# A change to a kernel

A Trainium2 kernel in Tile. Each change is traced through the code before it is run; then its result is given, and at the end why.

## The inputs

From the reference program:

~~~python
D_MODEL = 1024
BATCH = 1
SEQ = 512
DEPTH = 1
N_HEADS = 16
HEAD_DIM = 64
N_KV = 4
GROUP = N_HEADS // N_KV
ROPE_DIM = HEAD_DIM // 4
ROPE_THETA = 500000.0
CMP_BLOCK = 32
CMP_STRIDE = 16
CMP_HIDDEN = 4 * HEAD_DIM
SEL_BLOCK = 64
SEL_TOPK = 16
WINDOW = 512
Q_BLOCK = 128
CONV_DIM = D_MODEL
CONV_WIDTH = 31
D_FF = ((8 * D_MODEL // 3 + 255) // 256) * 256
EPS = 1e-6
kernel_name = "hybrid_nsa_conformer_gated_block"
SPLIT_SIZES = [N_HEADS * HEAD_DIM] + [N_KV * HEAD_DIM] * 6 + [3 * N_HEADS, CONV_DIM, CONV_DIM, D_MODEL, D_MODEL]
IN_COLS = sum(SPLIT_SIZES)
_first_inputs = setup_inputs
_narrow_inputs = setup_inputs
~~~

The reference program's inputs, by name, type and shape:

~~~text
x: float32 [1, 512, 1024]
positions: int32 [1, 512]
norm_mix_g: float32 [1024]
w_in: float32 [1024, 6704]
cmp_k_pos: float32 [32, 64]
cmp_k_w1: float32 [2048, 256]
cmp_k_w2: float32 [256, 64]
cmp_v_pos: float32 [32, 64]
cmp_v_w1: float32 [2048, 256]
cmp_v_w2: float32 [256, 64]
conv_w: float32 [31, 1, 1024]
conv_b: float32 [1024]
conv_norm_g: float32 [1024]
conv_norm_b: float32 [1024]
w_conv_out: float32 [1024, 1024]
b_conv_out: float32 [1024]
w_out: float32 [1024, 1024]
norm_ffn_g: float32 [1024]
w_ffn_gate: float32 [1024, 2816]
w_ffn_up: float32 [1024, 2816]
w_ffn_down: float32 [2816, 1024]
norm_final_g: float32 [1024]
~~~

## The kernel

This version passes the check below.

~~~python
import math
from contextlib import ExitStack
import concourse.bass as bass
import concourse.tile as tile
from concourse import mybir
from concourse._compat import with_exitstack
from concourse.masks import make_identity
F32 = mybir.dt.float32
F32R = mybir.dt.float32r
BF = mybir.dt.bfloat16
I32 = mybir.dt.int32
AF = mybir.ActivationFunctionType
OP = mybir.AluOpType
AX = mybir.AxisListType
PSUM = bass.MemoryType.PSUM
D = 1024
S = 512
KT = D // 128
NT = S // 128
DFF = 2816
FT = DFF // 128
TAPS = 31
NCMP = 32
THETA = 500000.0
EPS = 1e-6
NEG = -1e30
TWO_PI = 2.0 * math.pi
C_Q, C_KC, C_VC, C_KS, C_VS, C_KW, C_VW = 0, 1024, 1280, 1536, 1792, 2048, 2304
C_GN, C_UA, C_UB, C_GA, C_GC = 2560, 2608, 3632, 4656, 5680
@with_exitstack
def hybrid_block(
    ctx: ExitStack,
    tc: tile.TileContext,
    x, positions, norm_mix_g, w_in,
    cmp_k_pos, cmp_k_w1, cmp_k_w2, cmp_v_pos, cmp_v_w1, cmp_v_w2,
    conv_w, conv_b, conv_norm_g, conv_norm_b, w_conv_out, b_conv_out,
    w_out, norm_ffn_g, w_ffn_gate, w_ffn_up, w_ffn_down, norm_final_g,
    out,
):
    nc = tc.nc
    x2 = x.rearrange("b s d -> (b s) d")
    o2 = out.rearrange("b s d -> (b s) d")
    cp = ctx.enter_context(tc.tile_pool(name="const", bufs=1))
    wp = ctx.enter_context(tc.tile_pool(name="weights", bufs=3))
    ap = ctx.enter_context(tc.tile_pool(name="acts", bufs=16))
    psum_a = ExitStack()
    ps = psum_a.enter_context(tc.tile_pool(name="ps", bufs=1, space=PSUM))
    bstack = ExitStack()
    bp = bstack.enter_context(tc.tile_pool(name="mid", bufs=16))
    kp = bstack.enter_context(tc.tile_pool(name="keys", bufs=4))
    astack = ExitStack()
    pa = astack.enter_context(tc.tile_pool(name="att", bufs=1))
    def acts(name, dt=F32):
        return ap.tile([128, S], dt, name=name, tag="A")
    def mid(name):
        return bp.tile([128, 544], F32, name=name, tag="B")
    phase = {"early": True, "n": 0, "lo_dve": False}
    def dense(name):
        tag = "dense"
        if phase["early"]:
            phase["n"] += 1
            tag = ("dense", "sc")[phase["n"] % 2]
        return ps.tile([128, 512], F32, name=name, tag=tag, bufs=2 if tag == "dense" else 3)
    def scp(name):
        return ps.tile([128, 512], F32, name=name, tag="sc", bufs=3)
    def trp(name):
        return ps.tile([128, 512], F32, name=name, tag="tr", bufs=2)
    idn = cp.tile([128, 128], F32, name="idn")
    make_identity(nc, idn)
    idb = cp.tile([128, 128], BF, name="idb")
    nc.vector.tensor_copy(idb, idn)
    ones = cp.tile([128, 128], F32, name="ones")
    nc.vector.memset(ones, 1.0 / D)
    half = cp.tile([128, 4], F32, name="half")
    nc.vector.memset(half, -0.5)
    epsc = cp.tile([128, 1], F32, name="epsc")
    nc.vector.memset(epsc, EPS)
    def rstd_of(ss, n):
        r = cp.tile([128, n], F32, name="rstd", tag="rstd", bufs=4)
        nc.vector.tensor_scalar(r, ss, 1.0 / D, EPS, op0=OP.mult, op1=OP.add)
        nc.gpsimd.tensor_tensor(r, r, half[:, :n], op=OP.pow)
        return r
    xt, hs = [], []
    for t in range(NT):
        xx = pa.tile([128, 1056], F32, name=f"x{t}", tag="S4", bufs=4)
        nc.sync.dma_start(xx[:, :D], x2[t * 128:(t + 1) * 128, :])
        xt.append(xx)
    vst = cp.tile([48, 128], F32, name="vst")
    vecs = [norm_mix_g, conv_b, conv_norm_g, conv_norm_b, b_conv_out, norm_ffn_g]
    for i, v in enumerate(vecs):
        nc.scalar.dma_start(vst[8 * i:8 * i + 8, :], v.rearrange("(a p) -> a p", p=128))
    pst = cp.tile([4, 128], I32, name="pst")
    nc.scalar.dma_start(pst, positions.rearrange("b (a p) -> (b a) p", p=128))
    cst = cp.tile([124, 2, 128], F32, name="cst")
    nc.scalar.dma_start(
        cst, conv_w.rearrange("j o (a p) -> (j o a) p", p=128).rearrange("(u r) p -> r u p", r=124))
    pv0 = trp("tvec")
    nc.tensor.transpose(pv0[:, :48], vst, idn[:48, :48])
    vec = cp.tile([128, 6, 8], F32, name="vec")
    nc.vector.tensor_copy(vec.rearrange("p a b -> p (a b)"), pv0[:, :48])
    g_mix, cb, lng, lnb, bco, g_ffn = (vec[:, i, :] for i in range(6))
    for t in range(NT):
        ss = cp.tile([128, 1], F32, name="ss", tag="ss", bufs=4)
        sq = pa.tile([128, D], BF, name="xsq", tag="pt", bufs=5)
        h = xt[t]
        nc.scalar.activation(sq[:, :D], h[:, :D], AF.Square, accum_out=ss)
        r = rstd_of(ss, 1)
        nc.vector.tensor_scalar(h[:, :D], h[:, :D], r, None, op0=OP.mult)
        hs.append(h)
    hT_hi, hT_lo = [], []
    for k in range(KT):
        p = trp(f"hT{k}")
        for t in range(NT):
            nc.tensor.transpose(p[:, t * 128:(t + 1) * 128], hs[t][:, k * 128:(k + 1) * 128], idn)
        hi, lo = acts(f"hThi{k}", F32R), acts(f"hTlo{k}", F32R)
        nc.scalar.activation(hi, p, AF.Copy, scale=g_mix[:, k:k + 1])
        nc.vector.scalar_tensor_tensor(lo, p, g_mix[:, k:k + 1], hi.bitcast(F32),
                                       op0=OP.mult, op1=OP.subtract)
        hT_hi.append(hi)
        hT_lo.append(lo)
    pc0 = trp("tcw")
    for u in range(2):
        nc.tensor.transpose(pc0[:, u * 124:(u + 1) * 124], cst[:, u, :], idn[:124, :124])
    cw = cp.tile([128, TAPS, 8], F32, name="cw")
    nc.vector.tensor_copy(cw.rearrange("p a b -> p (a b)"), pc0[:, :248])
    psf = cp.tile([4, 128], F32, name="psf")
    nc.vector.tensor_copy(psf, pst)
    pp0 = trp("tpos")
    nc.tensor.transpose(pp0[:, :4], psf, idn[:4, :4])
    post = cp.tile([128, NT], F32, name="post")
    nc.vector.tensor_copy(post, pp0[:, :4])
    inv = cp.tile([128, 8], F32, name="inv")
    for i in range(8):
        nc.vector.memset(inv[:, i:i + 1], float(THETA ** (-(2.0 * i) / 16.0)))
    ang = cp.tile([128, NT, 8], F32, name="ang")
    nc.vector.tensor_tensor(ang, post[:, :, None].to_broadcast([128, NT, 8]),
                            inv[:, None, :].to_broadcast([128, NT, 8]), op=OP.mult)
    MAGIC = 12582912.0
    kq = cp.tile([128, NT, 8], F32, name="kq")
    nc.vector.tensor_scalar(kq, ang, 1.0 / TWO_PI, None, op0=OP.mult)
    nc.vector.tensor_scalar(kq, kq, MAGIC, None, op0=OP.add)
    nc.vector.tensor_scalar(kq, kq, MAGIC, None, op0=OP.subtract)
    rest = TWO_PI
    for bits in (7, 15, 24, None):
        if bits is None:
            part = rest
        else:
            q = 2.0 ** (bits - 3)
            part = math.floor(rest * q) / q if bits < 24 else math.floor(rest * 2.0 ** 23) / 2.0 ** 23
        rest -= part
        nc.vector.scalar_tensor_tensor(ang, kq, -part, ang, op0=OP.mult, op1=OP.add)
    nc.vector.tensor_scalar(ang, ang, 3.1415925, -3.1415925, op0=OP.min, op1=OP.max)
    sn = cp.tile([128, NT, 8], F32, name="sn")
    cs = cp.tile([128, NT, 8], F32, name="cs")
    nc.scalar.activation(sn, ang, AF.Sin)
    nc.scalar.activation(cs, ang, AF.Sin, scale=0.5)
    nc.vector.tensor_mul(cs, cs, cs)
    nc.vector.tensor_scalar(cs, cs, -2.0, 1.0, op0=OP.mult, op1=OP.add)
    rope = []
    for j, sc in enumerate((1.0, 0.125)):
        c2 = cp.tile([128, NT, 2, 8], F32, name=f"c2{j}")
        nc.vector.tensor_scalar(c2, cs[:, :, None, :].to_broadcast([128, NT, 2, 8]), sc, None, op0=OP.mult)
        ns = cp.tile([128, NT, 8], F32, name=f"ns{j}")
        nc.vector.tensor_scalar(ns, sn, -sc, None, op0=OP.mult)
        sp = cp.tile([128, NT, 8], F32, name=f"sp{j}")
        nc.vector.tensor_scalar(sp, sn, sc, None, op0=OP.mult)
        rope.append((c2.rearrange("p t a b -> p t (a b)"), ns, sp))
    mdiag = cp.tile([128, 288], BF, name="mdiag")
    nc.gpsimd.memset(mdiag, 0.0)
    for b in range(2):
        v = mdiag[:, 160 * b:160 * b + 128]
        nc.gpsimd.affine_select(out=v, in_=v, pattern=[[-1, 128]], compare_op=OP.is_ge, fill=NEG,
                                base=0, channel_multiplier=1)
    mcmp = []
    for i in range(NT):
        m = mdiag[:, 128:160] if i == 0 else cp.tile([128, NCMP], BF, name=f"mcmp{i}")
        if i:
            nc.gpsimd.memset(m, 0.0)
        nc.gpsimd.affine_select(out=m, in_=m, pattern=[[-16, NCMP]], compare_op=OP.is_ge, fill=NEG,
                                base=128 * i - 31, channel_multiplier=1)
        mcmp.append(m)
    valid = cp.tile([128, 1], F32, name="valid")
    nc.gpsimd.memset(valid, 1.0)
    nc.gpsimd.affine_select(out=valid, in_=valid, pattern=[[0, 1]], compare_op=OP.is_ge, fill=0.0,
                            base=-31, channel_multiplier=1)
    def wload(src, k0, nk, c0, ncol):
        raw = wp.tile([128, 4, 256], F32, name="wr", tag="wr", bufs=3)
        nc.sync.dma_start(raw[:, :nk, :ncol],
                          src[k0 * 128:(k0 + nk) * 128, c0:c0 + ncol].rearrange("(k p) n -> p k n", p=128))
        hi = wp.tile([128, 4, 256], F32R, name="wh", tag="wh")
        lo = wp.tile([128, 4, 256], F32R, name="wl", tag="wl")
        nc.scalar.copy(hi[:, :nk, :ncol], raw[:, :nk, :ncol])
        eng = nc.vector if phase["lo_dve"] else nc.gpsimd
        eng.tensor_sub(lo[:, :nk, :ncol], raw[:, :nk, :ncol], hi[:, :nk, :ncol].bitcast(F32))
        return hi, lo
    def mm3(o, lh, ll, rh, rl, first, last):
        nc.tensor.matmul(o, lh, rh, start=first, stop=False, skip_group_check=True)
        nc.tensor.matmul(o, lh, rl, start=False, stop=False, skip_group_check=True)
        nc.tensor.matmul(o, ll, rh, start=False, stop=last, skip_group_check=True)
    def chan_g(src, c0, act_hi, act_lo, evac, ncol=256):
        nm_ = (ncol + 127) // 128
        p = [dense("pch") for _ in range(nm_)]
        for kh in range(2):
            wh, wl = wload(src, 4 * kh, 4, c0, ncol)
            for m in range(nm_):
                w = min(128, ncol - 128 * m)
                sl = slice(128 * m, 128 * m + w)
                for kk in range(4):
                    k = 4 * kh + kk
                    mm3(p[m][:w, :], wh[:, kk, sl], wl[:, kk, sl], act_hi[k], act_lo[k], k == 0, k == KT - 1)
                if kh:
                    evac(m, p[m])
            yield
    def tok_g(src, c0, act_hi, act_lo, evac, tts=(0, 1, 2, 3)):
        p = [dense("ptk") for _ in range(len(tts) // 2)]
        for kh in range(2):
            wh, wl = wload(src, 4 * kh, 4, c0, 256)
            for n, t in enumerate(tts):
                o = p[n // 2][:, 256 * (n % 2):256 * (n % 2) + 256]
                sl = slice(128 * t, 128 * t + 128)
                for kk in range(4):
                    k = 4 * kh + kk
                    mm3(o, act_hi[k][:, sl], act_lo[k][:, sl], wh[:, kk, :], wl[:, kk, :],
                        k == 0 and n % 2 == 0, k == KT - 1)
                if kh and n % 2:
                    evac(tts[n - 1], p[n // 2].rearrange("p (j c) -> p j c", j=2))
            yield
    def chan(*a, **k):
        for _ in chan_g(*a, **k):
            pass
    def tok(*a, **k):
        for _ in tok_g(*a, **k):
            pass
    zs = []
    for c in range(4):
        sg = []
        def ev_b(m, p):
            s = pa.tile([128, S], F32, name="sig", tag="S2", bufs=2)
            nc.scalar.activation(s, p, AF.Sigmoid)
            sg.append(s)
        def ev_a(m, p):
            z = mid("z")
            nc.vector.memset(z[:, 0:TAPS - 1], 0.0)
            nc.vector.tensor_mul(z[:, TAPS - 1:TAPS - 1 + S], p, sg[m])
            zs.append(z)
        chan(w_in, C_UB + 256 * c, hT_hi, hT_lo, ev_b)
        chan(w_in, C_UA + 256 * c, hT_hi, hT_lo, ev_a)
    gate = cp.tile([128, NT, 48], F32, name="gate")
    def ev_gn(m, p):
        s = pa.tile([128, S], F32, name="gns", tag="S2", bufs=2)
        nc.scalar.activation(s[:64, :], p[:64, :], AF.Sigmoid)
        q = trp("tgn")
        for t in range(NT):
            nc.tensor.transpose(q[:, 64 * t:64 * t + 64], s[:64, 128 * t:128 * t + 128], idn[:64, :64])
        nc.vector.tensor_copy(gate, q[:, :256].rearrange("p (t c) -> p t c", c=64)[:, :, :48])
        nc.vector.tensor_scalar(gate[:, 0, 0:16], gate[:, 0, 0:16], valid, None, op0=OP.mult)
    chan(w_in, C_GN, hT_hi, hT_lo, ev_gn, ncol=64)
    def rope_rows(p, u, tab, nh, dst):
        c2, ns, sp = rope[tab]
        pv = p.rearrange("p j (h d) -> p j h d", d=64)
        tb = lambda a, n: a[:, u:u + 2, None, :].to_broadcast([128, 2, nh, n])
        A = pa.tile([128, 2, nh, 16], F32, name="ropeA", tag="ropeA", bufs=1)
        B = pa.tile([128, 2, nh, 16], F32, name="ropeB", tag="ropeB", bufs=1)
        nc.vector.tensor_tensor(A, pv[:, :, :, 0:16], tb(c2, 16), op=OP.mult)
        nc.vector.tensor_tensor(B[:, :, :, 0:8], pv[:, :, :, 8:16], tb(ns, 8), op=OP.mult)
        nc.vector.tensor_tensor(B[:, :, :, 8:16], pv[:, :, :, 0:8], tb(sp, 8), op=OP.mult)
        dst(A, B)
    ktile = [kp.tile([128, 1056], F32R, name=f"kst{g}", tag="K") for g in range(4)]
    def key_blk(j, b):
        o = 544 + 128 * j if b else 128 * (3 - j)
        return slice(o, o + 128)
    def roped_tokens(c0, evT):
        tiles = []
        def ev(u, p):
            kd = pa.tile([128, 2, 4, 64], F32, name="kd", tag="pt", bufs=5)
            nc.scalar.copy(kd[:, :, :, 16:64], p.rearrange("p j (h d) -> p j h d", d=64)[:, :, :, 16:64])
            def dst(A, B):
                nc.vector.tensor_add(kd[:, :, :, 0:16], A, B)
            rope_rows(p, u, 0, 4, dst)
            tiles.append(kd)
        tok(w_in, c0, hT_hi, hT_lo, ev)
        for gp in range(2):
            q = trp("tk")
            for t in range(NT):
                src = tiles[t // 2][:, t % 2, 2 * gp:2 * gp + 2, :].rearrange("p g d -> p (g d)")
                nc.tensor.transpose(q[:, 128 * t:128 * t + 128], src, idn)
            evT(gp, q)
    def plain_tokens(c0, ev):
        tok(w_in, c0, hT_hi, hT_lo, ev)
    def cmp_raw(c0, roped):
        raw = [pa.tile([128, S], F32, name="kcraw", tag="q", bufs=8) for _ in range(2)]
        def evT(gp, q):
            for gg in range(2):
                v = q[64 * gg:64 * gg + 64, :].rearrange("p (u a) -> p a u", a=2)
                for a in range(2):
                    nc.scalar.copy(raw[gp][64 * a:64 * a + 64, 256 * gg:256 * gg + 256], v[:, a, :])
        if roped:
            roped_tokens(c0, evT)
            return raw
        tiles = []
        def ev(u, p):
            kd = pa.tile([128, 2, 4, 64], F32, name="kd", tag="pt", bufs=5)
            nc.scalar.copy(kd.rearrange("p j h d -> p j (h d)"), p)
            tiles.append(kd)
        tok(w_in, c0, hT_hi, hT_lo, ev)
        for gp in range(2):
            q = trp("tv")
            for t in range(NT):
                src = tiles[t // 2][:, t % 2, 2 * gp:2 * gp + 2, :].rearrange("p g d -> p (g d)")
                nc.tensor.transpose(q[:, 128 * t:128 * t + 128], src, idn)
            evT(gp, q)
        return raw
    def cmp_prep(raw, pos, w2):
        pstg = pa.tile([16, 128], F32, name="pstg", tag="pstg", bufs=1)
        nc.scalar.dma_start(pstg, pos.rearrange("(j a) d -> j (a d)", a=2))
        pp = trp("tposc")
        nc.tensor.transpose(pp[:, :16], pstg, idn[:16, :16])
        pt = pa.tile([128, 16], F32, name="cpos", tag="cpos", bufs=1)
        nc.vector.tensor_copy(pt, pp[:, :16])
        w2t = pa.tile([128, 2, 64], F32, name="w2t", tag="w2t", bufs=1)
        nc.scalar.dma_start(w2t, w2.rearrange("(k p) n -> p k n", p=128))
        parts = []
        for ab in range(2):
            tmp = pa.tile([128, 1024], F32, name="kctmp", tag="qd", bufs=2)
            hi = pa.tile([128, 1056], F32R, name="kchi", tag="S4", bufs=4)
            lo = pa.tile([128, 1056], F32R, name="kclo", tag="S4", bufs=4)
            for gp in range(2):
                nc.vector.tensor_tensor(tmp[:, 512 * gp:512 * gp + 512].rearrange("p (n j) -> p n j", j=8),
                                        raw[gp].rearrange("p (n j) -> p n j", j=8),
                                        pt[:, None, 8 * ab:8 * ab + 8].to_broadcast([128, 64, 8]), op=OP.add)
            nc.scalar.copy(hi[:, :1024], tmp)
            nc.vector.tensor_sub(lo[:, :1024], tmp, hi[:, :1024].bitcast(F32))
            if ab:
                nc.vector.memset(hi[:, 1024:1032].bitcast(F32), 0.0)
                nc.vector.memset(lo[:, 1024:1032].bitcast(F32), 0.0)
            parts.append((hi, lo))
        return parts, w2t
    def cmp_mlp(prep, w1, finish):
        parts, w2t = prep
        hp = scp("phid")
        for ab in range(2):
            hi, lo = parts[ab]
            for q4 in range(2):
                wh, wl = wload(w1, 8 * ab + 4 * q4, 4, 0, 256)
                for kk in range(4):
                    j = 4 * q4 + kk
                    o = j + 8 * ab
                    mm3(hp[:, :256], hi[:, o:o + 1017:8], lo[:, o:o + 1017:8], wh[:, kk, :], wl[:, kk, :],
                        ab == 0 and j == 0, ab == 1 and j == 7)
        hid = pa.tile([128, 256], F32, name="hid", tag="pt", bufs=5)
        nc.scalar.activation(hid, hp[:, :256], AF.Silu)
        tp = trp("thid")
        for kk in range(2):
            nc.tensor.transpose(tp[:, 128 * kk:128 * kk + 128], hid[:, 128 * kk:128 * kk + 128], idn)
        finish(tp, w2t)
    def fin_k(tp, w2t):
        hT = pa.tile([128, 2, 128], F32, name="hTk", tag="pt", bufs=5)
        nc.vector.tensor_copy(hT.rearrange("p a b -> p (a b)"), tp[:, :256])
        o = trp("pkc")
        for kk in range(2):
            nc.tensor.matmul(o[:64, :128], w2t[:, kk, :], hT[:, kk, :], start=(kk == 0), stop=(kk == 1))
        for g in range(4):
            sl = slice(32 * g, 32 * g + 32)
            nc.scalar.copy(ktile[g][0:64, 512:544], o[:64, sl])
            nc.vector.tensor_sub(ktile[g][64:128, 512:544], o[:64, sl], ktile[g][0:64, 512:544].bitcast(F32))
    vcmp = pa.tile([128, 4, 128], F32R, name="vcmp")
    nc.gpsimd.memset(vcmp.bitcast(F32), 0.0)
    def fin_v(tp, w2t):
        hT = pa.tile([128, 2, 4, 2, 32], F32, name="hTv", tag="pt", bufs=5)
        tv = tp[:, :256].rearrange("p (k g n) -> p k g n", k=2, g=4)
        for kk in range(2):
            nc.vector.tensor_copy(hT[:, kk], tv[:, kk, :, None, :].to_broadcast([128, 4, 2, 32]))
        o = trp("pvc")
        for g in range(4):
            for kk in range(2):
                nc.tensor.matmul(o[:64, 64 * g:64 * g + 64], hT[:, kk, g].rearrange("p a n -> p (a n)"),
                                 w2t[:, kk, :], start=(kk == 0), stop=(kk == 1))
        ov = o[:64, :256].rearrange("p (g d) -> p g d", d=64)
        nc.scalar.copy(vcmp[0:64, :, 0:64], ov)
        nc.vector.tensor_sub(vcmp[0:64, :, 64:128], ov, vcmp[0:64, :, 0:64].bitcast(F32))
    def keys(c0, b):
        def evT(gp, q):
            for gg in range(2):
                r = slice(64 * gg, 64 * gg + 64)
                r2 = slice(64 - 64 * gg, 128 - 64 * gg)
                K = ktile[2 * gp + gg]
                if b:
                    nc.scalar.copy(K[r, 544:1056], q[r, :])
                    nc.vector.tensor_sub(K[r2, 544:1056], q[r, :], K[r, 544:1056].bitcast(F32))
                else:
                    for j in range(NT):
                        js = slice(128 * j, 128 * j + 128)
                        kb = key_blk(j, 0)
                        nc.scalar.copy(K[r, kb], q[r, js])
                        nc.vector.tensor_sub(K[r2, kb], q[r, js], K[r, kb].bitcast(F32))
        roped_tokens(c0, evT)
    def values(c0, b):
        vt = pa.tile([128, NT, 4, 2, 64], F32R, name=f"v{b}")
        def ev(u, p):
            for j in range(2):
                pj = p[:, j, :].rearrange("p (g d) -> p g d", d=64)
                nc.scalar.copy(vt[:, u + j, :, 0, :], pj)
                nc.vector.tensor_sub(vt[:, u + j, :, 1, :], pj, vt[:, u + j, :, 0, :].bitcast(F32))
        plain_tokens(c0, ev)
        return vt
    raw_k = cmp_raw(C_KC, True)
    raw_v = cmp_raw(C_VC, False)
    prep_k = cmp_prep(raw_k, cmp_k_pos, cmp_k_w2)
    keys(C_KS, 0)
    keys(C_KW, 1)
    cmp_mlp(prep_k, cmp_k_w1, fin_k)
    prep_v = cmp_prep(raw_v, cmp_v_pos, cmp_v_w2)
    vals = [values(C_VS, 0)]
    cmp_mlp(prep_v, cmp_v_w1, fin_v)
    vals.append(values(C_VW, 1))
    def query_dense(g, qd):
        def ev(u, p):
            d = pa.tile([128, 2, 4, 2, 64], F32, name="qd", tag="qd", bufs=2)
            pv = p.rearrange("p j (h d) -> p j h d", d=64)
            for j in range(2):
                nc.scalar.activation(d[:, j, :, :, 16:64],
                                     pv[:, j, :, None, 16:64].to_broadcast([128, 4, 2, 48]), AF.Copy, scale=0.125)
            def dst(A, B):
                for j in range(2):
                    nc.vector.tensor_tensor(d[:, j, :, :, 0:16], A[:, j, :, None, :].to_broadcast([128, 4, 2, 16]),
                                            B[:, j, :, None, :].to_broadcast([128, 4, 2, 16]), op=OP.add)
            rope_rows(p, u, 1, 4, dst)
            qd.append(d)
        return tok_g(w_in, C_Q + 256 * g, hT_hi, hT_lo, ev)
    def query_split(qd, pr):
        res = []
        for h in (2 * pr, 2 * pr + 1):
            t4 = trp("tq")
            for t in range(NT):
                nc.tensor.transpose(t4[:, 128 * t:128 * t + 128],
                                    qd[t // 2][:, t % 2, h].rearrange("p a d -> p (a d)"), idn)
            hi = pa.tile([128, S], F32R, name="qhi", tag="q", bufs=8)
            lo = pa.tile([128, S], F32R, name="qlo", tag="q", bufs=8)
            nc.scalar.copy(hi, t4)
            nc.vector.tensor_sub(lo, t4, hi.bitcast(F32))
            res.append((hi, lo))
        return res
    pcs = []
    for j in range(2):
        t_ = pa.tile([128, 256], F32R, name=f"pc{j}")
        nc.gpsimd.memset(t_.bitcast(F32), 0.0)
        pcs.append(t_)
    cnt = [0]
    def unit(g, qs, i, att, pr):
        tsl = slice(128 * i, 128 * i + 128)
        Dn = cp.tile([128, 3, 2], F32, name="Dn", tag="Dn", bufs=3)
        Ps = []
        dg = mdiag[:, 0:128]
        s0, w1 = 128 * (3 - i), 544 + 128 * (i + 1)
        sblk, wblk = key_blk(i, 0), key_blk(i, 1)
        if i == 0:
            banks = [(384, 672, [(384, 672, mdiag)], [(1, 384, 512), (0, 512, 544), (2, 544, 672)])]
        elif i < 3:
            banks = [(s0, 544, [(sblk.start, sblk.stop, dg), (512, 544, mcmp[i])], [(1, s0, 512), (0, 512, 544)]),
                     (544, w1, [(wblk.start, wblk.stop, dg)], [(2, 544, w1)])]
        else:
            banks = [(0, 512, [(0, 128, dg)], [(1, 0, 512)]),
                     (544, 1056, [(wblk.start, wblk.stop, dg)], [(2, 544, 1056)]),
                     (512, 768, [(512, 544, mcmp[i])], [(0, 512, 544)])]
        anchor = None
        for hh in range(2):
            qh, ql = qs[hh]
            K = ktile[g]
            nm = cp.tile([128, 3], F32, name="nm", tag="nm", bufs=4)
            P = pa.tile([128, 1056], F32, name="P", tag="S4", bufs=4)
            for (a, e, masks, branches) in banks:
                sc = scp("sc")
                first = nc.tensor.matmul(sc[:, :e - a], qh[:, tsl], K[:, a:e], start=True, stop=False)
                anchor = anchor or first
                nc.tensor.matmul(sc[:, :e - a], ql[:, tsl], K[:, a:e], start=False, stop=False)
                for mi, (ma_, me, mt) in enumerate(masks):
                    nc.tensor.matmul(sc[:, ma_ - a:me - a], idb, mt, start=False, stop=(mi == len(masks) - 1))
                for (b, ba, be) in branches:
                    nc.vector.tensor_reduce(out=nm[:, b:b + 1], in_=sc[:, ba - a:be - a], axis=AX.X, op=OP.max,
                                            negate=True)
                for (b, ba, be) in branches:
                    nc.scalar.activation(P[:, ba:be], sc[:, ba - a:be - a], AF.Exp, bias=nm[:, b:b + 1],
                                         accum_out=Dn[:, b, hh:hh + 1])
            Ps.append(P)
        R = cp.tile([128, 3, 2], F32, name="R", tag="R", bufs=3)
        nc.vector.reciprocal(R.rearrange("p a b -> p (a b)"), Dn.rearrange("p a b -> p (a b)"))
        h0 = 4 * g + 2 * pr
        gv = gate[:, i, :].rearrange("p (b h) -> p b h", b=3)[:, :, h0:h0 + 2]
        nc.vector.tensor_mul(R, R, gv)
        for hh in range(2):
            P = Ps[hh]
            for (b, ba, be) in ((1, s0, 512), (2, 544, w1), (0, 512, 544)):
                if b == 2:
                    nc.gpsimd.tensor_tensor(P[:, ba:be], P[:, ba:be],
                                            R[:, b, hh:hh + 1].to_broadcast([128, be - ba]), op=OP.mult)
                else:
                    nc.vector.tensor_scalar(P[:, ba:be], P[:, ba:be], R[:, b, hh:hh + 1], None, op0=OP.mult)
        pv = ps.tile([128, 256], F32, name="pv", tag="pv", bufs=1)
        for j in range(i + 1):
            t4 = trp("tP")
            for b in range(2):
                for hh in range(2):
                    nc.tensor.transpose(t4[:, 256 * b + 128 * hh:256 * b + 128 * hh + 128], Ps[hh][:, key_blk(j, b)], idn)
            ph = pa.tile([128, S], F32R, name="pth", tag="pt", bufs=5)
            pl = pa.tile([128, S], F32R, name="ptl", tag="pt", bufs=5)
            nc.scalar.copy(ph, t4)
            nc.vector.tensor_sub(pl, t4, ph.bitcast(F32))
            for b in range(2):
                lh = vals[b][:, j, g].rearrange("p a d -> p (a d)")
                nc.tensor.matmul(pv, lh, ph[:, 256 * b:256 * b + 256], start=(j == 0 and b == 0), stop=False)
                nc.tensor.matmul(pv, lh, pl[:, 256 * b:256 * b + 256], start=False, stop=False)
        t4 = trp("tPc")
        for hh in range(2):
            nc.tensor.transpose(t4[:32, 128 * hh:128 * hh + 128], Ps[hh][:, 512:544], idn)
        pc = pcs[cnt[0] % 2]
        cnt[0] += 1
        nc.scalar.copy(pc[0:32, :], t4[:32, :256])
        nc.vector.tensor_sub(pc[32:64, :], t4[:32, :256], pc[0:32, :].bitcast(F32))
        nc.tensor.matmul(pv, vcmp[:, g, :], pc, start=False, stop=True)
        tmp = pa.tile([64, 256], F32, name="pvt", tag="pvt", bufs=1)
        nc.scalar.copy(tmp, pv[64:128, :])
        for hh in range(2):
            nc.vector.tensor_add(att[64 * hh:64 * hh + 64, tsl], pv[0:64, 128 * hh:128 * hh + 128],
                                 tmp[:, 128 * hh:128 * hh + 128])
        return anchor.ins
    def tanh_tiles(c0, dst):
        def ev(m, p):
            nc.scalar.activation(dst[m], p, AF.Tanh, scale=0.5)
        return chan_g(w_in, c0, hT_hi, hT_lo, ev)
    cts = [None] * 8
    def conv_pair(c0):
        for c in (c0, c0 + 1):
            cts[c] = mid(f"ct{c}")
        for j in range(TAPS):
            for c in (c0, c0 + 1):
                z, a = zs[c], cts[c][:, :S]
                if j == 0:
                    nc.vector.tensor_scalar(a, z[:, 0:S], cw[:, 0, c:c + 1], cb[:, c:c + 1], op0=OP.mult, op1=OP.add)
                else:
                    nc.vector.scalar_tensor_tensor(a, z[:, j:j + S], cw[:, j, c:c + 1], a, op0=OP.mult, op1=OP.add)
    def colsum(srcs):
        acc = pa.tile([128, S], F32, name="acc", tag="acc", bufs=1)
        nc.gpsimd.tensor_add(acc, srcs[0], srcs[1])
        for s_ in srcs[2:]:
            nc.gpsimd.tensor_add(acc, acc, s_)
        p = trp("pstat")
        nc.tensor.matmul(p, ones, acc, start=True, stop=True)
        return p
    def conv_norm():
        mean = colsum([c[:, :S] for c in cts])
        acc = pa.tile([128, S], F32, name="acc2", tag="acc", bufs=1)
        for c in range(8):
            cc = cts[c][:, :S]
            nc.vector.tensor_sub(cc, cc, mean)
        for c in range(8):
            cc = cts[c][:, :S]
            if c == 0:
                nc.scalar.activation(acc, cc, AF.Square)
            else:
                sq = pa.tile([128, S], F32, name="sq", tag="S2", bufs=2)
                nc.scalar.activation(sq, cc, AF.Square)
                nc.gpsimd.tensor_add(acc, acc, sq)
        var = trp("pvar")
        nc.tensor.matmul(var, ones, acc, start=True, stop=True)
        rs = pa.tile([128, S], F32, name="rs", tag="acc", bufs=1)
        nc.scalar.activation(rs, var, AF.Sqrt, bias=epsc)
        nc.vector.reciprocal(rs, rs)
        for c in range(8):
            cc = cts[c][:, :S]
            nc.vector.tensor_mul(cc, cc, rs)
        for c in range(8):
            cc = cts[c][:, :S]
            nc.scalar.activation(cc, cc, AF.Silu, scale=lng[:, c:c + 1], bias=lnb[:, c:c + 1])
    for c in range(4):
        conv_pair(2 * c)
    ma, gcs = [], []
    phase["early"] = False
    def gc_tiles():
        kt_ = kp.tile([128, 1056], F32, name="gc", tag="K")
        dst = [kt_[:, 0:512], kt_[:, 512:1024]]
        n = len(gcs)
        gcs.extend(dst)
        return tanh_tiles(C_GC + 128 * n, dst)
    qds = {0: []}
    for _ in query_dense(0, qds[0]):
        pass
    qs = {(0, 0): query_split(qds[0], 0), (0, 1): query_split(qds[0], 1)}
    work = []
    anchors = {}
    def fill(n):
        if work and n >= 0:
            with tc.issue_after(anchors[n]):
                while work:
                    try:
                        next(work[0])
                        break
                    except StopIteration:
                        work.pop(0)
    LAG = 1
    for g in range(4):
        gts = [mid("gt") for _ in range(2)]
        work.append(tanh_tiles(C_GA + 256 * g, [t_[:, :S] for t_ in gts]))
        if g < 3:
            qds[g + 1] = []
            work.append(query_dense(g + 1, qds[g + 1]))
        if g:
            work.append(gc_tiles())
        for pr in range(2):
            if g and pr == 0:
                qs[g, 0] = query_split(qds[g], 0)
            att = pa.tile([128, S], F32, name="att", tag="S2", bufs=2)
            for i in range(NT):
                n = 8 * g + 4 * pr + i
                anchors[n] = unit(g, qs[g, pr], i, att, pr)
                fill(n - LAG)
                if g and pr == 0 and i == 1:
                    qs[g, 1] = query_split(qds[g], 1)
            m = gts[pr]
            nc.vector.scalar_tensor_tensor(m[:, :S], m[:, :S], 1.0, att, op0=OP.add, op1=OP.mult)
            ma.append(m)
        if g == 0:
            conv_norm()
    work.append(gc_tiles())
    while work:
        fill(31)
    astack.close()
    phase["lo_dve"] = True
    tstack = ExitStack()
    xp = tstack.enter_context(tc.tile_pool(name="res", bufs=1, side="right"))
    x1 = [xp.tile([128, D], F32, name=f"x1_{t}") for t in range(NT)]
    ystack = ExitStack()
    yp = ystack.enter_context(tc.tile_pool(name="tail", bufs=1, side="right"))
    y_hi, y_lo = [], []
    for c in range(8):
        cc = cts[c][:, :S]
        hi = yp.tile([128, S], F32R, name=f"yh{c}")
        lo = yp.tile([128, S], F32R, name=f"yl{c}")
        nc.scalar.copy(hi, cc)
        nc.vector.tensor_sub(lo, cc, hi.bitcast(F32))
        y_hi.append(hi)
        y_lo.append(lo)
    m_hi, m_lo = [], []
    for c in range(4):
        def ev(m, p, c=c):
            ch = 2 * c + m
            cv = yp.tile([128, S], F32, name="cv", tag="cv", bufs=2)
            nc.scalar.activation(cv, p, AF.Identity, bias=bco[:, ch:ch + 1])
            nc.vector.scalar_tensor_tensor(cv, gcs[ch], 1.0, cv, op0=OP.add, op1=OP.mult)
            nc.vector.tensor_add(cv, cv, ma[ch][:, :S])
            hi, lo = acts(f"mhi{ch}", F32R), acts(f"mlo{ch}", F32R)
            nc.scalar.copy(hi, cv)
            nc.vector.tensor_sub(lo, cv, hi.bitcast(F32))
            m_hi.append(hi)
            m_lo.append(lo)
        chan(w_conv_out, 256 * c, y_hi, y_lo, ev)
    for t in range(NT):
        nc.sync.dma_start(x1[t], x2[t * 128:(t + 1) * 128, :])
    h2_hi = [None] * KT
    h2_lo = [None] * KT
    for th in range(2):
        for c in range(4):
            def ev(u, p, c=c):
                for j in range(2):
                    xs = x1[u + j][:, 256 * c:256 * c + 256]
                    nc.vector.scalar_tensor_tensor(xs, p[:, j, :], 0.5, xs, op0=OP.mult, op1=OP.add)
            tok(w_out, 256 * c, m_hi, m_lo, ev, tts=(2 * th, 2 * th + 1))
        hh = []
        for t in (2 * th, 2 * th + 1):
            ss = cp.tile([128, 1], F32, name="ss", tag="ss", bufs=4)
            h = yp.tile([128, D], F32, name="h2", tag="h2", bufs=2)
            nc.scalar.activation(h, x1[t], AF.Square, accum_out=ss)
            r = rstd_of(ss, 1)
            nc.vector.tensor_scalar(h, x1[t], r, None, op0=OP.mult)
            hh.append(h)
        for k in range(KT):
            if th == 0:
                h2_hi[k], h2_lo[k] = acts(f"h2hi{k}", F32R), acts(f"h2lo{k}", F32R)
            p = trp("th2")
            for j in range(2):
                nc.tensor.transpose(p[:, 128 * j:128 * j + 128], hh[j][:, 128 * k:128 * k + 128], idn)
            sl = slice(256 * th, 256 * th + 256)
            nc.scalar.activation(h2_hi[k][:, sl], p[:, :256], AF.Copy, scale=g_ffn[:, k:k + 1])
            nc.vector.scalar_tensor_tensor(h2_lo[k][:, sl], p[:, :256], g_ffn[:, k:k + 1],
                                           h2_hi[k][:, sl].bitcast(F32), op0=OP.mult, op1=OP.subtract)
    ystack.close()
    bstack.close()
    psum_a.close()
    fp = ctx.enter_context(tc.tile_pool(name="ffn", bufs=1))
    ps2 = ctx.enter_context(tc.tile_pool(name="ps2", bufs=4, space=PSUM))
    a_hi = [fp.tile([128, S], F32R, name=f"ahi{f}") for f in range(FT)]
    a_lo = [fp.tile([128, S], F32R, name=f"alo{f}") for f in range(FT)]
    gfin = fp.tile([128, D], F32, name="gfin")
    nc.scalar.dma_start(gfin, norm_final_g[None, :].to_broadcast([128, D]))
    for c in range(DFF // 256):
        halves = ((0, 256), (256, 512)) if c == 0 else ((0, 512),)
        wg = [wload(w_ffn_gate, 4 * kh, 4, 256 * c, 256) for kh in range(2)]
        sgs = []
        for m in range(2):
            p = ps2.tile([128, 512], F32, name="pg", tag="dense", bufs=6)
            for (n0, n1) in halves:
                for k in range(KT):
                    wh, wl = wg[k // 4]
                    sl = slice(128 * m, 128 * m + 128)
                    mm3(p[:, n0:n1], wh[:, k % 4, sl], wl[:, k % 4, sl], h2_hi[k][:, n0:n1], h2_lo[k][:, n0:n1],
                        k == 0, k == KT - 1)
            s_ = fp.tile([128, S], F32, name="sil", tag="sil", bufs=3)
            nc.scalar.activation(s_, p, AF.Silu)
            sgs.append(s_)
        wu = [wload(w_ffn_up, 4 * kh, 4, 256 * c, 256) for kh in range(2)]
        for m in range(2):
            f = 2 * c + m
            p = ps2.tile([128, 512], F32, name="pu", tag="dense", bufs=6)
            for k in range(KT):
                wh, wl = wu[k // 4]
                sl = slice(128 * m, 128 * m + 128)
                mm3(p, wh[:, k % 4, sl], wl[:, k % 4, sl], h2_hi[k], h2_lo[k], k == 0, k == KT - 1)
            s_ = sgs[m]
            nc.vector.tensor_mul(s_, p, s_)
            nc.scalar.copy(a_hi[f], s_)
            nc.vector.tensor_sub(a_lo[f], s_, a_hi[f].bitcast(F32))
    sums = fp.tile([128, NT, 4], F32, name="sums")
    for c in range(4):
        pd = [ps2.tile([128, 512], F32, name=f"pd{u}", tag="dense", bufs=6) for u in range(2)]
        for k0 in range(0, FT, 4):
            nk = min(4, FT - k0)
            wh, wl = wload(w_ffn_down, k0, nk, 256 * c, 256)
            for t in range(NT):
                o = pd[t // 2][:, 256 * (t % 2):256 * (t % 2) + 256]
                sl = slice(128 * t, 128 * t + 128)
                for kk in range(nk):
                    k = k0 + kk
                    first = k == 0 and t % 2 == 0
                    nc.tensor.matmul(o, a_hi[k][:, sl], wh[:, kk, :], start=first, stop=False, skip_group_check=True)
                    nc.tensor.matmul(o, a_hi[k][:, sl], wl[:, kk, :], start=False, stop=False, skip_group_check=True)
                    nc.tensor.matmul(o, a_lo[k][:, sl], wh[:, kk, :], start=False, stop=(k == FT - 1),
                                     skip_group_check=True)
        for t in range(NT):
            o = pd[t // 2][:, 256 * (t % 2):256 * (t % 2) + 256]
            xs = x1[t][:, 256 * c:256 * c + 256]
            nc.vector.tensor_add(xs, o, xs)
            sq = fp.tile([128, 256], F32, name="sqf", tag="sqf", bufs=2)
            nc.scalar.activation(sq, xs, AF.Square, accum_out=sums[:, t, c:c + 1])
    for t in range(NT):
        ss = cp.tile([128, 1], F32, name="ss", tag="ss", bufs=4)
        nc.vector.reduce_sum(out=ss, in_=sums[:, t, :], axis=AX.X)
        r = rstd_of(ss, 1)
        nc.vector.scalar_tensor_tensor(x1[t], x1[t], r, gfin, op0=OP.mult, op1=OP.mult)
        nc.sync.dma_start(o2[t * 128:(t + 1) * 128, :], x1[t])
    tstack.close()
_INS = ['x', 'positions', 'norm_mix_g', 'w_in', 'cmp_k_pos', 'cmp_k_w1', 'cmp_k_w2', 'cmp_v_pos', 'cmp_v_w1',
        'cmp_v_w2', 'conv_w', 'conv_b', 'conv_norm_g', 'conv_norm_b', 'w_conv_out', 'b_conv_out', 'w_out',
        'norm_ffn_g', 'w_ffn_gate', 'w_ffn_up', 'w_ffn_down', 'norm_final_g']
_OUTS = [((1, 512, 1024), 'float32')]
def kernel(**inputs):
    import numpy as _np
    import concourse.bacc as _bacc
    from concourse.bass_utils import run_bass_kernel_spmd as _run
    nc = _bacc.Bacc("TRN2", target_bir_lowering=False, num_devices=1)
    arrays, args = {}, []
    for name in _INS:
        a = _np.ascontiguousarray(_np.asarray(inputs[name]))
        arrays[f"in_{name}_dram"] = a
        args.append(nc.dram_tensor(f"in_{name}_dram", a.shape, mybir.dt.from_np(a.dtype), kind="ExternalInput").ap())
    for i, (shape, dtype) in enumerate(_OUTS):
        dt = mybir.dt.from_np(_np.dtype(dtype))
        args.append(nc.dram_tensor(f"out_{i}_dram", shape, dt, kind="ExternalOutput").ap())
    with tile.TileContext(nc) as tc:
        hybrid_block(tc, *args)
    r = _run(nc, [arrays], core_ids=[0])
    return r.results[0]["out_0_dram"]
~~~

## The check

Each version is built for the chip and then run in the instruction-level simulator with its race detector on. The run must end, and the outputs must be finite and agree with the reference within bounds. A version can fail by a data race, a semaphore race, a deadlock, NaN or inf, wrong values, a read of memory that it has not written, or a refusal by the build. The simulator fills memory that was never written with NaN and refuses most reads of bytes that still belong to an earlier tile. Tile gives a tile its slot at its first write; tiles of one tag take their slots in the order in which the code first writes them, while other ready work may be reordered; a deadlock over slots is found when the kernel is built. The race detector takes semaphore waits and drains, with what follows from them, as order. Queue order serves between TensorE's matmuls and transposes, except in the row-tile case below; on another engine it does not order a compute instruction's write after an earlier compute instruction's read, whatever the distance. It also counts as data races, when nothing orders them, two engines on one PSUM bank and 32-partition quadrant, reads included; two matmuls from different row tiles of one tiling mode into one bank and quadrant; and two Pool instructions in which different Q7 cores both read or both write the same 16 partitions, the cores being counted from each operand's start partition. A wait on an engine's compute instruction covers its earlier compute instructions. Most reads of SBUF or PSUM bytes last written under another tensor's name are refused, padding included.

## Change 1, to the kernel above

~~~diff
--- before.py
+++ after.py
@@ -46,14 +46,14 @@
     psum_a = ExitStack()
     ps = psum_a.enter_context(tc.tile_pool(name="ps", bufs=1, space=PSUM))
     bstack = ExitStack()
-    bp = bstack.enter_context(tc.tile_pool(name="mid", bufs=16))
+    bp = bstack.enter_context(tc.tile_pool(name="mid", bufs=8))
     kp = bstack.enter_context(tc.tile_pool(name="keys", bufs=4))
     astack = ExitStack()
     pa = astack.enter_context(tc.tile_pool(name="att", bufs=1))
     def acts(name, dt=F32):
         return ap.tile([128, S], dt, name=name, tag="A")
-    def mid(name):
-        return bp.tile([128, 544], F32, name=name, tag="B")
+    def mid(name, tag="Z"):
+        return bp.tile([128, 544 if tag == "Z" else S], F32, name=name, tag=tag)
     phase = {"early": True, "n": 0, "lo_dve": False}
     def dense(name):
         tag = "dense"
@@ -82,7 +82,7 @@
         return r
     xt, hs = [], []
     for t in range(NT):
-        xx = pa.tile([128, 1056], F32, name=f"x{t}", tag="S4", bufs=4)
+        xx = pa.tile([128, 1056], F32, name=f"x{t}", tag="S4", bufs=6)
         nc.sync.dma_start(xx[:, :D], x2[t * 128:(t + 1) * 128, :])
         xt.append(xx)
     vst = cp.tile([48, 128], F32, name="vst")
@@ -184,7 +184,7 @@
     nc.gpsimd.affine_select(out=valid, in_=valid, pattern=[[0, 1]], compare_op=OP.is_ge, fill=0.0,
                             base=-31, channel_multiplier=1)
     def wload(src, k0, nk, c0, ncol):
-        raw = wp.tile([128, 4, 256], F32, name="wr", tag="wr", bufs=3)
+        raw = wp.tile([128, 4, 256], F32, name="wr", tag="wr", bufs=2)
         nc.sync.dma_start(raw[:, :nk, :ncol],
                           src[k0 * 128:(k0 + nk) * 128, c0:c0 + ncol].rearrange("(k p) n -> p k n", p=128))
         hi = wp.tile([128, 4, 256], F32R, name="wh", tag="wh")
@@ -235,7 +235,7 @@
     for c in range(4):
         sg = []
         def ev_b(m, p):
-            s = pa.tile([128, S], F32, name="sig", tag="S2", bufs=2)
+            s = pa.tile([128, S], F32, name="sig", tag="pt", bufs=5)
             nc.scalar.activation(s, p, AF.Sigmoid)
             sg.append(s)
         def ev_a(m, p):
@@ -247,7 +247,7 @@
         chan(w_in, C_UA + 256 * c, hT_hi, hT_lo, ev_a)
     gate = cp.tile([128, NT, 48], F32, name="gate")
     def ev_gn(m, p):
-        s = pa.tile([128, S], F32, name="gns", tag="S2", bufs=2)
+        s = pa.tile([128, S], F32, name="gns", tag="pt", bufs=5)
         nc.scalar.activation(s[:64, :], p[:64, :], AF.Sigmoid)
         q = trp("tgn")
         for t in range(NT):
@@ -322,8 +322,8 @@
         parts = []
         for ab in range(2):
             tmp = pa.tile([128, 1024], F32, name="kctmp", tag="qd", bufs=2)
-            hi = pa.tile([128, 1056], F32R, name="kchi", tag="S4", bufs=4)
-            lo = pa.tile([128, 1056], F32R, name="kclo", tag="S4", bufs=4)
+            hi = pa.tile([128, 1056], F32R, name="kchi", tag="S4", bufs=6)
+            lo = pa.tile([128, 1056], F32R, name="kclo", tag="S4", bufs=6)
             for gp in range(2):
                 nc.vector.tensor_tensor(tmp[:, 512 * gp:512 * gp + 512].rearrange("p (n j) -> p n j", j=8),
                                         raw[gp].rearrange("p (n j) -> p n j", j=8),
@@ -446,7 +446,7 @@
         nc.gpsimd.memset(t_.bitcast(F32), 0.0)
         pcs.append(t_)
     cnt = [0]
-    def unit(g, qs, i, att, pr):
+    def unit(g, qs, i, m, pr):
         tsl = slice(128 * i, 128 * i + 128)
         Dn = cp.tile([128, 3, 2], F32, name="Dn", tag="Dn", bufs=3)
         Ps = []
@@ -467,7 +467,7 @@
             qh, ql = qs[hh]
             K = ktile[g]
             nm = cp.tile([128, 3], F32, name="nm", tag="nm", bufs=4)
-            P = pa.tile([128, 1056], F32, name="P", tag="S4", bufs=4)
+            P = pa.tile([128, 1056], F32, name="P", tag="S4", bufs=6)
             for (a, e, masks, branches) in banks:
                 sc = scp("sc")
                 first = nc.tensor.matmul(sc[:, :e - a], qh[:, tsl], K[:, a:e], start=True, stop=False)
@@ -517,11 +517,13 @@
         nc.scalar.copy(pc[0:32, :], t4[:32, :256])
         nc.vector.tensor_sub(pc[32:64, :], t4[:32, :256], pc[0:32, :].bitcast(F32))
         nc.tensor.matmul(pv, vcmp[:, g, :], pc, start=False, stop=True)
+        att = pa.tile([128, 128], F32, name="att", tag="att", bufs=2)
         tmp = pa.tile([64, 256], F32, name="pvt", tag="pvt", bufs=1)
         nc.scalar.copy(tmp, pv[64:128, :])
         for hh in range(2):
-            nc.vector.tensor_add(att[64 * hh:64 * hh + 64, tsl], pv[0:64, 128 * hh:128 * hh + 128],
+            nc.vector.tensor_add(att[64 * hh:64 * hh + 64, :], pv[0:64, 128 * hh:128 * hh + 128],
                                  tmp[:, 128 * hh:128 * hh + 128])
+        nc.vector.scalar_tensor_tensor(m[:, tsl], m[:, tsl], 1.0, att, op0=OP.add, op1=OP.mult)
         return anchor.ins
     def tanh_tiles(c0, dst):
         def ev(m, p):
@@ -530,7 +532,7 @@
     cts = [None] * 8
     def conv_pair(c0):
         for c in (c0, c0 + 1):
-            cts[c] = mid(f"ct{c}")
+            cts[c] = mid(f"ct{c}", "C")
         for j in range(TAPS):
             for c in (c0, c0 + 1):
                 z, a = zs[c], cts[c][:, :S]
@@ -538,41 +540,42 @@
                     nc.vector.tensor_scalar(a, z[:, 0:S], cw[:, 0, c:c + 1], cb[:, c:c + 1], op0=OP.mult, op1=OP.add)
                 else:
                     nc.vector.scalar_tensor_tensor(a, z[:, j:j + S], cw[:, j, c:c + 1], a, op0=OP.mult, op1=OP.add)
-    def colsum(srcs):
-        acc = pa.tile([128, S], F32, name="acc", tag="acc", bufs=1)
-        nc.gpsimd.tensor_add(acc, srcs[0], srcs[1])
-        for s_ in srcs[2:]:
-            nc.gpsimd.tensor_add(acc, acc, s_)
-        p = trp("pstat")
-        nc.tensor.matmul(p, ones, acc, start=True, stop=True)
-        return p
-    def conv_norm():
-        mean = colsum([c[:, :S] for c in cts])
-        acc = pa.tile([128, S], F32, name="acc2", tag="acc", bufs=1)
-        for c in range(8):
-            cc = cts[c][:, :S]
-            nc.vector.tensor_sub(cc, cc, mean)
-        for c in range(8):
-            cc = cts[c][:, :S]
-            if c == 0:
-                nc.scalar.activation(acc, cc, AF.Square)
-            else:
-                sq = pa.tile([128, S], F32, name="sq", tag="S2", bufs=2)
-                nc.scalar.activation(sq, cc, AF.Square)
+    norm = {}
+    def conv_norm(stage):
+        cc = [c[:, :S] for c in cts]
+        if stage == 0:
+            acc = pa.tile([128, S], F32, name="acc", tag="acc", bufs=1)
+            nc.gpsimd.tensor_add(acc, cc[0], cc[1])
+            for c in range(2, 8):
+                nc.gpsimd.tensor_add(acc, acc, cc[c])
+            norm["sum"] = acc
+        elif stage == 1:
+            p = trp("pstat")
+            nc.tensor.matmul(p, ones, norm["sum"], start=True, stop=True)
+            mean = pa.tile([128, S], F32, name="mean", tag="acc", bufs=1)
+            nc.scalar.copy(mean, p)
+            for c in range(8):
+                nc.vector.tensor_sub(cc[c], cc[c], mean)
+        elif stage == 2:
+            acc = pa.tile([128, S], F32, name="acc2", tag="acc", bufs=1)
+            nc.scalar.activation(acc, cc[0], AF.Square)
+            for c in range(1, 8):
+                sq = pa.tile([128, S], F32, name="sq", tag="pt", bufs=5)
+                nc.scalar.activation(sq, cc[c], AF.Square)
                 nc.gpsimd.tensor_add(acc, acc, sq)
-        var = trp("pvar")
-        nc.tensor.matmul(var, ones, acc, start=True, stop=True)
-        rs = pa.tile([128, S], F32, name="rs", tag="acc", bufs=1)
-        nc.scalar.activation(rs, var, AF.Sqrt, bias=epsc)
-        nc.vector.reciprocal(rs, rs)
-        for c in range(8):
-            cc = cts[c][:, :S]
-            nc.vector.tensor_mul(cc, cc, rs)
-        for c in range(8):
-            cc = cts[c][:, :S]
-            nc.scalar.activation(cc, cc, AF.Silu, scale=lng[:, c:c + 1], bias=lnb[:, c:c + 1])
-    for c in range(4):
-        conv_pair(2 * c)
+            norm["sum"] = acc
+        elif stage == 3:
+            p = trp("pvar")
+            nc.tensor.matmul(p, ones, norm["sum"], start=True, stop=True)
+            rs = pa.tile([128, S], F32, name="rs", tag="acc", bufs=1)
+            nc.scalar.activation(rs, p, AF.Sqrt, bias=epsc)
+            nc.vector.reciprocal(rs, rs)
+            norm["rs"] = rs
+        elif stage == 4:
+            for c in range(8):
+                nc.vector.tensor_mul(cc[c], cc[c], norm["rs"])
+            for c in range(8):
+                nc.scalar.activation(cc[c], cc[c], AF.Silu, scale=lng[:, c:c + 1], bias=lnb[:, c:c + 1])
     ma, gcs = [], []
     phase["early"] = False
     def gc_tiles():
@@ -585,6 +588,8 @@
     for _ in query_dense(0, qds[0]):
         pass
     qs = {(0, 0): query_split(qds[0], 0), (0, 1): query_split(qds[0], 1)}
+    for c in range(3):
+        conv_pair(2 * c)
     work = []
     anchors = {}
     def fill(n):
@@ -608,18 +613,18 @@
         for pr in range(2):
             if g and pr == 0:
                 qs[g, 0] = query_split(qds[g], 0)
-            att = pa.tile([128, S], F32, name="att", tag="S2", bufs=2)
+            m = gts[pr]
+            ma.append(m)
             for i in range(NT):
                 n = 8 * g + 4 * pr + i
-                anchors[n] = unit(g, qs[g, pr], i, att, pr)
+                anchors[n] = unit(g, qs[g, pr], i, m, pr)
                 fill(n - LAG)
+                if n == 3:
+                    conv_pair(6)
+                if n in (8, 10, 11, 14, 15):
+                    conv_norm((8, 10, 11, 14, 15).index(n))
                 if g and pr == 0 and i == 1:
                     qs[g, 1] = query_split(qds[g], 1)
-            m = gts[pr]
-            nc.vector.scalar_tensor_tensor(m[:, :S], m[:, :S], 1.0, att, op0=OP.add, op1=OP.mult)
-            ma.append(m)
-        if g == 0:
-            conv_norm()
     work.append(gc_tiles())
     while work:
         fill(31)
~~~

### Trace

1. The hunks in order.
 - `mid`: pool bufs 16 to 8; two tags, "Z" (2176 B, 8 slots) and "C" (2048 B, 8 slots).
 - `x{t}`, `kchi`, `kclo`, `P`: tag "S4" goes from 4 to 6 slots of 4224 B.
 - `wload`: "wr" goes from 3 to 2 slots of 4096 B.
 - `sig`, `gns`: tag "S2" becomes "pt" (5 slots of 2048 B).
 - `unit`: takes `m` in place of `att`; allocates `att` [128,128] (tag "att", 2 slots), and multiplies into `m[:, tsl]` itself.
 - `conv_pair`: its tiles use tag "C".
 - `conv_norm`: split into five stages; `mean` is copied to SBUF; `sq` moves to "pt".
 - Three `conv_pair` calls move after the first query split, the fourth to n == 3; the norm stages go to n = 8, 10, 11, 14, 15.
 - Main loop: `m = gts[pr]` is taken before the units; the closing multiply over `m[:, :S]` is removed.

2. Space, per partition.
 - Acts: 16*2048 = 32768. Weights: (2+3+3)*4096 = 32768. Mid: 8*2176 + 8*2048 = 33792. Keys: 16896.
 - Att pool: S4 25344, pt 10240, rope 1024, q 16384, pstg/cpos/w2t 1088, qd 8192, vcmp 2048, v0 and v1 16384, pc 2048, pvt 1024, acc 2048, att 1024, giving 86848.
 - Const is 8392, plus about 440 of padding to 32 B.
 - The sum is about 211904 against about 208 KiB, the usable size the Trainium skill's SBUF page gives. It fits by about 1 KiB. The net growth is +8448 - 4096 - 1024 - 4096 + 1024 = 256 B.

3. S4, wr and pt slots. Can a ring stall? `x0..x3` take 4 of 6 S4 slots and end with the hT transposes. `prep_k` writes 4 tiles, `prep_v` 4 more; the first of those reuse slots freed by x tiles or by `prep_k`, whose reader `cmp_mlp(prep_k, ...)` is coded before `prep_v`. With wr at 2, each raw tile ends after the copy and the subtraction inside the same `wload`. In pt, `ev_b` makes two `sig` tiles per c, read by the following `ev_a`. No slot here waits on a later writer of its own tag.

4. Z and C slots. Eight z tiles fill Z; eight `ct` tiles fill C. The `gt` tiles call `mid("gt")`, so they take the default "Z". They can begin only when a z tile ends. z0..z5 end with the three `conv_pair` calls coded before the main loop; z6 and z7 end with `conv_pair(6)` at n == 3. Eight `gt` tiles in all then reuse eight slots, the last two in group g = 3. The slot order gives no cycle. It does mean that a `gt` tile's slot holds a z tile's old bytes, a point that matters below.

5. The new access in `unit` is `nc.vector.scalar_tensor_tensor(m[:, tsl], m[:, tsl], 1.0, att, op0=OP.add, op1=OP.mult)`. It reads `m` as an input. Who writes `m` before it? The only other writer is `tanh_tiles(C_GA + 256 * g, ...)`, whose `ev` does `nc.scalar.activation(dst[m], p, AF.Tanh, scale=0.5)`. That is a generator appended to `work`; nothing of it executes until `next(work[0])` in `fill`.

6. The first trips at g = 0, pr = 0.
 - `gts` makes two tiles with no write; `work` holds the tanh generator and the query generator for group 1.
 - i = 0, n = 0: `unit(0, ..., 0, m, 0)` is traced first, its last instruction reading `m[:, 0:128]`. Then `fill(-1)` fails `n >= 0` and does nothing.
 - n = 1: the unit reads `m[:, 128:256]`; `fill(0)` then runs the tanh generator's kh = 0 half, with no evacuation.
 - n = 2: the unit reads `m[:, 256:384]`; `fill(1)` runs kh = 1, and `if kh: evac(m, p[m])` writes both gate tiles in full.
 - n = 3: the unit reads `m[:, 384:512]`, now tanh output.
So units 0, 1 and 2 read the gate before any instruction has written it.

7. Could reordering put the tanh ahead of the read? Dependencies follow the traced order: the multiply touches `m` first, so the later tanh is a write after that access and has to stay behind it. `tc.issue_after(anchors[n])` only adds edges holding the filler behind a unit's first matmul; it brings nothing forward. The multiply is also the first write of `m`, so the slot is given there, and its input bytes are the ones lying in that slot.

8. What are those bytes? Every Z slot was written as a z tile: `memset(z[:, 0:TAPS - 1], 0.0)` and the product over columns 30..541. By name they last belong to z0 or another z, never to `gt`. Columns 0..127 of the slot are inside that range, so the first multiply reads bytes owned by an earlier tile. The check refuses exactly such a read.

9. Does the same occur later? At g = 1 the new tanh generator is appended before n = 8; work left from g = 0 is gone by then: tanh and query need 2 steps each, and `fill` at n = 1..7 supplies 7. Units 8 and on therefore run before the new tanh too: `fill(7)` after unit 8 does kh = 0, and kh = 1 follows unit 9. The fault recurs in each group for pr = 0; pr = 1 tiles are written by the same kh = 1 and are read afterwards, hence sound.

10. Had the read been allowed, the later tanh would overwrite columns 0..383 of `ma[0]`, dropping the attention product, so values would be wrong as well. That comes after the refused read.

11. Remaining places.
 - `att` in `unit`: both halves (partitions 0..63, 64..127, all 128 columns) are written by the two `tensor_add` before the multiply reads them.
 - `conv_norm`: stage 0 sits at n = 8 after `conv_pair(6)` at n = 3, so all `cts` exist. "acc" has one slot: `acc` ends with the `pstat` matmul, before `mean` is first written; `mean` ends before stage 2's `acc2`; `acc2` ends with `pvar` before `rs`. The chain has no cycle.
 - `nc.scalar.copy(mean, p)` reads PSUM on ScalarE, which the Trainium skill's PSUM page allows, and `mean` then serves VectorE from SBUF.
 - `y_hi` reads `cts` after stage 4 at n = 15, so those are final.

12. Weighed: the space and slot changes hold, and the norm stages are ordered by their tiles. The read of `m[:, 0:128]` at n = 0 precedes every write of that tile on every schedule, since it is fixed by the traced order. The forecast is a refused read of bytes still belonging to a z tile, met in the first attention unit; wrong values would be only a later consequence.

Verdict before the run: it reads memory that it has not written, or goes out of bounds (chance of passing: 3 in 100).

### Result

The version read memory that it had not written, or went out of bounds.

~~~text
RuntimeError: Attempt to read data for sbuf tensor gt_2302 (id: 279) accessed memory that's potentially conflicting with
  - z_406 (line 56, id: 80)
~~~

## Trying a fix

Steps 5, 6 and 8 found this: `gt_2302` is a gate tile, and `z_406` the earlier tile whose bytes its slot still holds. A repair must trace each tanh before its group's first unit, keeping the query steps late, behind the second query split.

~~~diff
--- before.py
+++ after.py
@@ -603,8 +603,12 @@
                         work.pop(0)
     LAG = 1
+    nxt = [mid("gt") for _ in range(2)]
+    for _ in tanh_tiles(C_GA, [t_[:, :S] for t_ in nxt]):
+        pass
     for g in range(4):
-        gts = [mid("gt") for _ in range(2)]
-        work.append(tanh_tiles(C_GA + 256 * g, [t_[:, :S] for t_ in gts]))
+        gts = nxt
         if g < 3:
+            nxt = [mid("gt") for _ in range(2)]
+            work.append(tanh_tiles(C_GA + 256 * (g + 1), [t_[:, :S] for t_ in nxt]))
             qds[g + 1] = []
             work.append(query_dense(g + 1, qds[g + 1]))
~~~

Group 0's gates are written before the loop, each later pair one group ahead, at n = 2, 9 and 17. Z slots come free in time: z0 to z5 end before the loop, z6 and z7 at n == 3. Query steps keep their places in groups 0 to 2, so `qd` slots turn over as before. No space is added. What remains is a second fault in the new norm stages, which the early stop may have hidden. Chance of passing: 86 in 100.

The patched version passed the check.

The run confirms that tracing each tanh before its group's first unit cures the fault; the patched version was not run on a chip. It gives up group 0's tanh as filler between units. "A repair must trace each tanh before its group's first unit" is too strong: holding each multiply back until its tanh is traced, with enough `att` slots for the products that wait, should serve too (not run). The run does not show that the query steps had to stay late.

## Why change 1 failed

The deciding rule, refusing a read of bytes last written under another tensor's name, comes from the check and the message; the order comes from the code. The message does not name the instruction, but the code reads a gate tile only in the new multiply and, long after every tanh, in the add into `cv`; so it is the new multiply. In the earlier kernel one multiply over `m[:, :S]` followed all four units of a `pr`, hence also the tanh evacuation.

A chip would be harmed too (not run): the multiply would use old `z` data, and the later tanh would overwrite the products.

The trace in hindsight. Steps 5 to 8 decided it, and the message confirms the kind of tiles they name. Step 9 is false in "Units 8 and on therefore run before the new tanh too": kh = 1 follows unit 9, so only units 8 and 9 of that group read early, while 10 and 11 read tanh output. Step 10's second fault, tanh over columns 0..383 of `ma[0]`, is absent from the patched version. That the patched version keeps the pools and norm stages of the change settles the space and slot doubts of steps 2 to 4 and 11 for the build and the simulator.

To carry over. When a consumer moves from after a loop into its iterations, step any generator that produces its input through the first trips, and check that the producing step is traced before the first read.
